# A change to a kernel

A Trainium2 kernel in raw Bass. Each change is traced through the code before it is run; then its result is given, and at the end why.

## The inputs

From the reference program:

~~~python
D_MODEL = 1024
BATCH = 1
SEQ = 256
DEPTH = 1
N_HEADS = 8
HEAD_DIM = 64
ATTN_WIDTH = N_HEADS * HEAD_DIM
ROPE_THETA = 10000.0
MOBA_BLOCK = 256
MOBA_TOPK = 3
Q_CHUNK = 64
SSM_GROUP_SIZE = 16
SSM_GROUPS = 32
SSM_WIDTH = SSM_GROUPS * SSM_GROUP_SIZE
SSM_STATE = 64
DT_MIN = 0.001
DT_MAX = 0.1
IN_WIDTH = SSM_WIDTH + 3 * ATTN_WIDTH + 2 * D_MODEL
N_EXPERTS = 32
TOP_K = 4
D_FF = D_MODEL
SWIGLU_ALPHA = 1.702
SWIGLU_LIMIT = 7.0
MOE_BLOCK = 128
NORM_EPS = 1e-6
NEG_INF = -1e30
DEPTH_2 = 4
N_MIXERS = 3
N_CONV_LAYERS = (DEPTH_2 + 2) // 3
N_POOL_LAYERS = (DEPTH_2 + 1) // 3
N_ATTN_LAYERS = DEPTH_2 // 3
CONV_WIDTH = 3
POOL_WINDOWS = (2, 4, 8, 16)
N_POOL_GROUPS = len(POOL_WINDOWS)
POOL_GROUP_CH = D_MODEL // N_POOL_GROUPS
HEAD_DIM_2 = 128
N_HEADS_2 = D_MODEL // (2 * HEAD_DIM_2)
Q_BLOCK = 128
NUM_BUCKETS = 32
MAX_DISTANCE = 128
D_FF_2 = ((8 * D_MODEL // 3 + 255) // 256) * 256
EPS = 1e-6
_drawn_inputs = setup_inputs
def setup_inputs(seed=0):
    out = dict(first_inputs(seed))
    for name, value in second_inputs(seed + 1).items():
        if name != "x":
            out[name + "_2"] = value
    return out
def setup_inputs(seed=0):
    import zlib
    import numpy as np
    out = dict(_drawn_inputs(seed))
    spreads = {}
    factors = {'ssm_lam_re': 8.0, 'b_gate': 8.0, 'b_up': 8.0, 'b_down': 8.0, 'lambda_k1_2': 8.0}
    for name, (base, spread) in spreads.items():
        noise = np.random.default_rng([zlib.crc32(name.encode()), seed]).standard_normal(out[name].shape)
        drawn = base * np.exp(spread * noise) if base else spread * noise
        out[name] = jnp.asarray(drawn.astype(out[name].dtype))
    for name, factor in factors.items():
        out[name] = (out[name] * factor).astype(out[name].dtype)
    return out
~~~

## The kernel

This version passes the check below. Parts that the changes do not touch are left out, as marked.

~~~python
from contextlib import ExitStack
import numpy as np
import concourse.bass as bass
from concourse import mybir
ALU = mybir.AluOpType
ACT = mybir.ActivationFunctionType
AX_X = mybir.AxisListType.X
F32 = mybir.dt.float32
F32R = mybir.dt.float32r
I32 = mybir.dt.int32
P = 128
T = 256
TT = T // P
D = 1024
KC = D // P
SSM_W = 512
SC = SSM_W // P
GROUPS, STATE, GCH = 32, 64, 16
ST = GROUPS * STATE // P
HEADS, HD = 8, 64
E, TOPK, F = 32, 4, 1024
CAP = 64
HALF = 512
EXTRA = T * TOPK // CAP
BLOCKS = E + EXTRA + 1
PASSES = -(-T // CAP)
LIMIT, ALPHA = 7.0, 1.702
# ... lines 28 to 33 left out
HEADS2, HD2 = 4, 128
# ... lines 35 to 39 left out
PIECE = 16 * P
SLOTS = 12
PRE_SLOTS = 8
RAW = 6
AHEAD = 4
EARLY = 1
EXPERT_PIECES = 12
FFN_PIECES = 3 * FC2
PI = float(np.pi)
ROUND = 1.5 * 2.0 ** 23
ARENA = 17306
# ... lines 51 to 53 left out
class Columns:
    def __init__(self):
        self.n, self.at = 0, {}
    def add(self, name, width):
        self.at[name] = (self.n, width)
# ... lines 59 to 75 stand in the diff
    for g, w in enumerate(POOL_WINDOWS):
        lo, hi = np.maximum(t - w // 2, 0), np.minimum(t + w - 1 - w // 2, T - 1)
        inside = (t[:, None] >= lo[None, :]) & (t[:, None] <= hi[None, :])
# ... lines 79 to 82 left out
    half, exact = BUCKETS // 2, BUCKETS // 4
# ... lines 84 to 87 left out
def constants():
    out = np.zeros((P, CON.n), np.float32)
    def put(name, value):
        at, w = CON.at[name]
# ... lines 92 to 96 left out
    rotate = np.zeros((P, P))
# ... lines 98 to 103 left out
    half = HD // 2
    freq = np.float32(10000.0) ** (-np.arange(half, dtype=np.float32) / np.float32(half))
    put("inv_freq", np.tile(freq, P // half)[:, None])
    put("eps", np.full((P, 1), EPS))
    put("slot", np.tile(np.arange(CAP), (P, 1)))
# ... lines 109 to 114 left out
class Chain:
    def __init__(self, engine, sem):
        self.engine, self.sem, self.n, self.before = engine, sem, 0, 0
    def __call__(self, instruction):
        self.n += 1
        instruction.then_inc(self.sem, 1)
        self.engine.wait_ge(self.sem, self.before + self.n)
ADA_FIRST = 4
# ... lines 123 to 134 left out
PRE = order_ahead_of_experts()
FRONT_SPLITS = ("y_a", 0, 1, 2, "y_s", 3, 4, "h0", 5, "h1", 6)
N_PRE = len(PRE)
GATES_AT = 2 * ADA_FIRST + 8
ATTN_AT = GATES_AT + HEADS + 2 * ADA_HEADS
# ... lines 140 to 155 stand in the diff
RESULTS = 2 * LAYERS + 1
def result_signals():
    table, n = [[("out_done", i + 1) for i in range(4)]], 4
    for layer in range(LAYERS):
        first, end = LAYER_AT[layer], LAYER_AT[layer] + MIXER_PIECES[layer]
# ... lines 161 to 174 left out
GAIN_ROW = [k + (k > POOL_RESULT) for k in range(RESULTS)]
# ... lines 176 to 184 left out
def late_fills(n):
    return n // RAW + 1
def build(nc, io):
    with ExitStack() as ctx:
        sems = {}
        def sem(name):
            if name not in sems:
                sems[name] = ctx.enter_context(nc.semaphore(name))
            return sems[name]
        def sb(name, shape, dt=F32):
            return ctx.enter_context(nc.sbuf_tensor(name, shape, dt))
# ... lines 196 to 215 stand in the diff
        ada_sum = sb("ada_sum", [P, 4 * P])
        coef = sb("coef", [P, 4, KC])
        etab = sb("etab", [P, BLOCKS], I32)
        basetab = sb("basetab", [P, BLOCKS])
        starts = sb("starts", [P, E], I32)
        nblk = sb("nblk", [P, 2], I32)
        lam2 = sb("lam2", [P, 2])
        lam_e = sb("lam_e", [P, 2])
        lam = sb("lam", [P, 1])
        subln = sb("subln", [P, 2])
        with nc.sbuf_tensor("arena", [P, ARENA], F32) as arena:
# ... lines 227 to 235 stand in the diff
            if len(dims) == 2:
                return v.rearrange("p (a b) -> p a b", b=dims[1])
            if len(dims) == 3:
                return v.rearrange("p (a b c) -> p a b c", b=dims[1], c=dims[2])
            return v
        def view(at, *dims):
            return shaped(arena[:, at:at + int(np.prod(dims))], dims)
        def parts(at, *dims):
            return shaped(arena_parts[:, at:at + int(np.prod(dims))], dims)
# ... lines 245 to 266 left out
        (ssm_dt, ssm_th, ssm_k, ssm_sa, ssm_ca, ssm_sin, ssm_cos, ssm_ar, ssm_r, lb_re, lb_im, f_re, f_im, ssm_den, ssm_a,
         ssm_b, pw_re, pw_im, pw_a, pw_b) = (view(10240 + n * ST, ST) for n in range(20))
        ssm_rad = view(16144, ST)
# ... lines 270 to 287 stand in the diff
        posm = view(16640, TT, E)
        wts = view(16704, TT, E)
# ... lines 290 to 296 left out
        owner = view(17208, BLOCKS)
        ahead = view(17208 + BLOCKS, BLOCKS)
        ended = view(14080, BLOCKS, E)
        ada_parts = (ada_sum[:], diagonal[:].rearrange("p a i -> p (a i)"))
# ... lines 301 to 307 stand in the diff
        sum_sq, part_sq, rstd_ln, rstd_out, x_sq, x_ln, rstd_t = (
            stats[:, a:b] for a, b in ((0, 4), (4, 6), (6, 8), (8, 10), (10, 12), (12, 14), (14, 16)))
        h2 = (shaped(x_parts[:], (KC, T)), parts(4096, KC, T))
# ... lines 311 to 313 left out
        stage = view(12544, 3, 2, T)
# ... lines 315 to 329 left out
        psum = ctx.enter_context(nc.psum_tensor("psum", [P, 8, 512], F32))
        def halves(b, n=1):
            return psum[:, b:b + n, :].rearrange("p a (m t) -> p (a m) t", t=T)
        y_a_parts = (parts(4096, SC, T), parts(5120, SC, T))
        y_s_parts = (parts(3072, SC, T), parts(8192, SC, T))
        h_parts = ((parts(12288, 4, T), parts(13312, 4, T)), (parts(10240, 4, T), parts(11264, 4, T)))
# ... lines 336 to 360 stand in the diff
        late = sem("late_pieces_read")
        def wide(half):
            return slice(HALF * half, HALF * half + HALF)
# ... lines 364 to 366 left out
            return 4 * (c // 4) + 2 * (c % 2) + (c % 4) // 2
        def side(half):
# ... lines 369 to 374 stand in the diff
            sp.dma_start(con[:, 0:CON_HEAD], io["con"][:, 0:CON_HEAD]).then_inc(sem("con_in"), 16)
            sp.dma_start(par[:, 0:PAR_HEAD], io["par"][:, 0:PAR_HEAD]).then_inc(sem("par_in"), 16)
            for n, (name, t) in enumerate(PRE):
                if n >= PRE_SLOTS:
                    sp.wait_ge(pieces, n + 1 - PRE_SLOTS)
                sp.dma_start(ring[:, n % PRE_SLOTS, :], io[name][t]).then_inc(full[n % PRE_SLOTS], 16)
                if n == 1:
                    sp.dma_start(x[:], io["x"][:]).then_inc(sem("x_in"), 16)
                if n == 2 * ADA_FIRST:
                    sp.dma_start(con[:, CON_HEAD:], io["con"][:, CON_HEAD:]).then_inc(sem("rest_in"), 16)
                    sp.dma_start(par[:, PAR_HEAD:], io["par"][:, PAR_HEAD:]).then_inc(sem("rest_in"), 16)
                    sp.dma_start(pos_i[:], io["pos"][:]).then_inc(sem("rest_in"), 16)
            sp.wait_ge(sem("phases_read"), 1)
            last_use = [(i, i % PRE_SLOTS) for i in range(N_PRE - PRE_SLOTS, N_PRE)]
# ... lines 389 to 429 stand in the diff
            for layer in range(LAYERS):
                n = LAYER_AT[layer]
                for t in range(MIXER_PIECES[layer]):
                    load_late(n + t, f"w_mix{layer}", t)
                n, t0 = n + MIXER_PIECES[layer], layer * FFN_PIECES
                for t in range(FFN_HEAD + FFN_BODY):
                    load_late(n + t, "w_ffn", t0 + t)
                with sp.Fori(1, FFN_TRIPS) as i:
                    for t in range(FFN_HEAD, FFN_HEAD + FFN_BODY):
                        sp.wait_ge(late, i * FFN_BODY + (n + t + 1 - RAW))
                        sp.dma_start(ring[:, (n + t) % RAW, :], row("w_ffn", i * FFN_BODY + (t0 + t))
                                     ).then_inc(late_full[(n + t) % RAW], 16)
                for t in range(FFN_PIECES - FFN_TAIL, FFN_PIECES):
                    load_late(n + t, "w_ffn", t0 + t)
            for i, (t, half) in enumerate(REGIONS):
                sp.wait_ge(sem("out_ready"), i + 1)
                cols = slice(4 * half, 4 * half + 4)
                sp.dma_start(io["out"][:, cols, tok(t)], x[:, cols, tok(t)]).then_inc(sem("out_written"), 16)
            sp.wait_ge(sem("out_written"), 4 * 16)
        @block.tensor
        def _(pe):
# ... lines 451 to 473 left out
            def next_slot():
                slot = at["piece"] % PRE_SLOTS
# ... lines 476 to 481 left out
            def conditioning(bank, fill=0):
                for half in range(2):
                    slot = next_slot()
                    for k in range(4):
                        last = mm(psum[32 * k:32 * k + 32, bank, :], cond[:, 4 * half + k:4 * half + k + 1].broadcast_to([P, 32]),
                                  ring[:, slot, k * 512:(k + 1) * 512], start=half == 0, stop=half == 1,
                                  skip_group_check=True, tile_position=(0, 32 * k))
# ... lines 489 to 504 left out
            def pair(src, ready=None):
# ... lines 506 to 510 left out
                slot = next_slot()
# ... lines 512 to 553 left out
            def rotate(n):
# ... lines 555 to 564 left out
            for half in range(2):
                slot = next_slot()
# ... lines 567 to 576 left out
            def attend(head):
# ... lines 578 to 581 left out
                for t, n in ((0, P), (1, 2 * P)):
                    out = psum[:, 7, t * P:t * P + n]
                    mm(out, q_a[rows, c, t * P:(t + 1) * P], k_a[rows, c, 0:n], start=t == 0, stop=False,
                       skip_group_check=True)
                    last = mm(out[:, n - P:n], mask_parts[:, 0:P], mask_parts[:, P:2 * P], start=False, stop=True,
                              skip_group_check=True)
# ... lines 588 to 593 left out
            def attend_out(head):
# ... lines 595 to 603 left out
                mm(out[:, P:2 * P], v_a[:, 1, cols], probs_t[:, 2 * P:3 * P], start=False, stop=True,
                   skip_group_check=True).then_inc(sem("attn_done"), 1)
            def gates_of(head, ahead=()):
                pe.wait_ge(sem("pair_read"), 8 + head)
                slot = next_slot()
# ... lines 609 to 644 left out
            def quad(src, b):
                slot = next_slot()
# ... lines 647 to 742 left out
            def gather():
                for t in range(TT):
                    for half in range(2):
                        last = mm(psum[side(half), 6, :], sel[:, t, :], h_tok[:, t, half * HALF:(half + 1) * HALF],
                                  start=t == 0, stop=t == TT - 1, skip_group_check=True)
                last.then_inc(sem("gathered"), 1)
            def turn_gathered(b):
                pe.wait_ge(sem("g_tok_ready"), b + 1)
# ... lines 751 to 769 stand in the diff
                pe.wait_ge(sem("act_ready"), b + 1)
                for m in range(4):
                    last = turn(psum[:, 5, m * P:(m + 1) * P], act_e[:, m * P:(m + 1) * P], ident)
                last.then_inc(sem("act_turned"), 1)
            def turn_places(b):
                pe.wait_ge(sem("gate_read"), b + 1)
                pe.wait_ge(sem("sel_w_ready"), b + 1)
# ... lines 777 to 792 stand in the diff
                for t in range(TT):
                    for half in range(2):
                        last = mm(psum[:, 2 * t + half, :], sel_t[side(half), tok(t)], y_tok[side(half), :],
                                  start=False, stop=False, skip_group_check=True)
                last.then_inc(sem("scatter_done"), 1)
            def last_scatter(b):
                pe.wait_ge(sem("y_tok_ready"), b)
                for t, half in REGIONS:
                    mm(psum[:, 2 * t + half, :], sel_t[side(half), tok(t)], y_tok[side(half), :],
                       start=False, stop=True, skip_group_check=True).then_inc(sem("out_done"), 1)
# ... lines 803 to 833 left out
            blocks = pe.value_load(nblk[0:1, 0:1], min_val=E, max_val=E + EXTRA)
            final = pe.value_load(nblk[0:1, 1:2], min_val=E - 1, max_val=E + EXTRA - 1)
            with pe.Fori(1, final) as b:
                expert = pe.value_load(etab[0:1, bass.ds(b, 1)], min_val=0, max_val=E - 1)
# ... lines 838 to 850 left out
            pe.wait_ge(sem("hg_ready"), blocks)
            pe.wait_ge(sem("picked_ready"), blocks)
            pe.wait_ge(sem("sel_t_ready"), final)
            pe.wait_ge(sem("act_t_ready"), final)
            hidden(0, E - 1)
            hidden(1, E - 1)
# ... lines 857 to 863 stand in the diff
            at["result"] = at["turned"] = at["spread"] = 0
            def next_input(bank):
# ... lines 866 to 888 left out
            def bank_of_pair(reader):
# ... lines 890 to 892 left out
                pair_readers.append((sem(reader), 1 + sum(r[0] is sem(reader) for r in pair_readers)))
# ... lines 894 to 904 left out
            def late_pair(src, reader, ready=None):
                bank = bank_of_pair(reader)
# ... lines 907 to 1119 left out
        def _(act):
# ... lines 1121 to 1127 left out
                    act.wait_ge(sem("rstd_used"), at["norm"] - 1)
# ... lines 1129 to 1171 left out
                    go(squared, halves(at["pair"] % 2), ACT.Square, scale=scale).then_inc(sem("squares_ready"), 1)
                go(dst, halves(at["pair"] % 2), fn, scale=scale).then_inc(sem("pair_read"), 1)
# ... lines 1174 to 1192 left out
            def softmax_exp(head):
# ... lines 1194 to 1196 left out
                for t, m in ((0, P), (1, 2 * P)):
                    last = go(probs[:, t * P:t * P + m], psum[:, 7, t * P:t * P + m], ACT.Exp, bias=sng[:, t:t + 1],
                              scale=HD ** -0.5, accum_out=ssum[:, t:t + 1])
# ... lines 1200 to 1206 left out
            def columns_out(head):
                if head >= 0:
                    act.wait_ge(sem("ada_summed"), ADA_FIRST + head + 1)
                    at_ = 4 * (ADA_FIRST + head)
# ... lines 1211 to 1260 left out
            for i in range(4):
                pair_out(mixed[:, 2 * i:2 * i + 2, :], n, scale=1.0 / 8, squared=squares[:, 2 * i:2 * i + 2, :])
                n += 1
                if i == 1:
                    act.wait_ge(sem("bias_in"), 4 * 16)
                    for at_ in (E, 3 * E):
                        go(high[at_:at_ + E], bias_raw[at_:at_ + E], ACT.Copy).then_inc(sem("bias_split"), 1)
                    for at_ in (0, 2 * E):
                        go(bias[at_:at_ + E], bias_raw[at_:at_ + E], ACT.Copy).then_inc(sem("bias_split"), 1)
                if i == 2:
                    act.wait_ge(sem("line_read"), 2)
                    act.dma_start(line_dram.ap()[:, 0:2 * T - 1], line[:, 0:2 * T - 1]).then_inc(sem("line_out"), 16)
# ... lines 1273 to 1278 left out
            go(strips, psum[:, 2, 0:T], ACT.Copy).then_inc(sem("strips_read"), 1)
            def x_turned_out(t):
                act.wait_ge(sem("tokens_turned"), 2 * t + 1)
                for half in range(2):
                    go(x_t[:, t, wide(half)], psum[:, half, :], ACT.Copy).then_inc(sem("tokens_ready"), 1)
            x_turned_out(0)
            act.dma_start(b_down[0:E, :], io["bias"][0:E, 2 * F:3 * F]).then_inc(sem("b_down_in"), 16)
            act.wait_ge(sem("top_ready"), 1)
            for t in range(TT):
                last = go(wts[:, t, :], lg[:, t, :], ACT.Exp, bias=nv1[:, t:t + 1])
            last.then_inc(sem("route_exp"), 1)
# ... lines 1290 to 1296 stand in the diff
                act.wait_ge(sem("gathered"), b + 1)
                go(g_tok, psum[:, 6, :], ACT.Copy).then_inc(sem("g_tok_ready"), 1)
            def turned_out(b):
                act.wait_ge(sem("g_turned"), b + 1)
                go(hg, psum[:, 6, :].rearrange("p (m h c) -> p m h c", h=2, c=CAP), ACT.Copy).then_inc(sem("hg_ready"), 1)
# ... lines 1302 to 1305 left out
            go(wts_t[0:E, :], psum[0:E, 2, 0:T], ACT.Copy).then_inc(sem("wts_t_ready"), 1)
            def load_gain(row):
                if row >= RESULTS + 1:
                    return
                act.dma_start(gains[:, (row + 1) % 2, :], bass.AP(gain_dram, gain_block(row) * D, [[0, P], [1, D]])
                              ).then_inc(sem(f"gain_in{row % 2}"), 16)
# ... lines 1312 to 1315 left out
            act.dma_start(gain_dram.ap()[0:rows, :], gains_t[:, 0:P]).then_inc(sem("gain_out"), 16)
            for i in range(2):
                act.dma_start(gain_dram.ap()[rows + i * KC:rows + (i + 1) * KC, :], gains_t[0:KC, (i + 1) * P:(i + 2) * P]
                              ).then_inc(sem("gain_out"), 16)
            act.wait_ge(sem("tables"), 2)
# ... lines 1321 to 1327 stand in the diff
                   ).then_inc(sem("act_t_ready"), 1)
            def expert_result(b):
                act.wait_ge(pieces, b * EXPERT_PIECES + (N_PRE + EXPERT_PIECES))
                act.wait_ge(sem("scatter_done"), b + 1)
                go(y_tok, psum[:, 7, :], ACT.Copy).then_inc(sem("y_tok_ready"), 1)
            final = act.value_load(nblk[0:1, 1:2], min_val=E - 1, max_val=E + EXTRA - 1)
# ... lines 1334 to 1339 left out
            g2 = pa("norm_g2", 4 * LAYERS, KC)
            def late_first(n, i=None):
# ... lines 1342 to 1353 stand in the diff
            act.wait_ge(sem("gain_out"), 3 * 16)
            expert_gate(final)
            expert_turned(final)
# ... lines 1357 to 1363 left out
            def result_norm(bank, which=range(4)):
# ... lines 1365 to 1367 left out
                for i, (t, half) in enumerate(regions_of(k)):
# ... lines 1369 to 1377 left out
                    else:
                        step(go(rstd_ln[:, t:t + 1], sum_sq[:, 2 * t + 1:2 * t + 2], ACT.Ln, bias=part_sq[:, t:t + 1],
                                scale=1.0 / D))
                        go(rstd_out[:, t:t + 1], rstd_ln[:, t:t + 1], ACT.Exp, scale=-0.5).then_inc(sem("result_rstd"), 1)
# ... lines 1382 to 1384 left out
            def x_rstd():
                at["x_norm"] += 1
                step(go(x_ln, x_sq, ACT.Ln, bias=co("eps"), scale=1.0 / D))
                go(rstd_t, x_ln, ACT.Exp, scale=-0.5).then_inc(sem("x_rstd"), 1)
# ... lines 1389 to 1417 left out
            for layer in range(LAYERS):
# ... lines 1419 to 1453 left out
                else:
# ... lines 1455 to 1461 left out
                    for t in range(TT):
                        for half in range(2):
                            go(v2[:, t, half * 512:(half + 1) * 512], psum[:, 2 * t + half, :], ACT.Copy,
                               scale=rstd_t[:, t:t + 1]).then_inc(sem("v2_read"), 1)
                    def scores_exp(i):
                        act.wait_ge(sem("max2_ready"), i + 1)
                        for s in range(2):
                            last = go(p2[i % 2][:, s, :], halves(SCORE_BANKS[i % 3])[:, s, :], ACT.Exp,
                                      bias=ng2[:, i % 2, s:s + 1], accum_out=sm2[:, i % 2, s:s + 1])
# ... lines 1471 to 1512 left out
                    act.wait_ge(sem("line_out"), 16)
# ... lines 1514 to 1560 left out
        def _(pool):
            pool.wait_ge(sem("bias_split"), 2)
            for at_ in (E, 3 * E):
                nc.gpsimd.tensor_tensor(bias[at_:at_ + E], bias_raw[at_:at_ + E], high[at_:at_ + E], ALU.subtract
# ... lines 1565 to 1588 stand in the diff
            step = Chain(dve, sem("dve_steps"))
            at = {"norm": 0}
            def tt(out, a, b, op):
                return v.tensor_tensor(out, a, b, op)
            def ts(out, a, s1, s2, op0, op1=ALU.bypass):
                return v.tensor_scalar(out, a, s1, s2, op0, op1)
# ... lines 1595 to 1657 left out
            ada_b, first = pa("ada_b"), 4 * ADA_FIRST
# ... lines 1659 to 1668 left out
                        dve.wait_ge(sem("rstd_used"), at["norm"])
# ... lines 1670 to 1675 left out
                        last.then_inc(sem("rstd_used"), 1)
# ... lines 1677 to 1691 left out
                dve.sem_inc(sem("rstd_used"), 1)
# ... lines 1693 to 1748 left out
            v.tensor_copy(mask_parts[:, P:2 * P], co("causal"))
            turned = view(15616, 2, T)
            for n in range(SC):
# ... lines 1752 to 1759 left out
                if n == 1:
                    c_re, c_im = pa("c_re", ST, 32), pa("c_im", ST, 32)
# ... lines 1762 to 1907 left out
            ts(nblk[:, 1:2], end_[:, E - 1:E], -1.0, None, ALU.add).then_inc(sem("tables"), 1)
# ... lines 1909 to 1911 left out
            blocks = dve.value_load(nblk[0:1, 0:1], min_val=E, max_val=E + EXTRA)
# ... lines 1913 to 1919 left out
            def weigh(b, chosen):
                dve.wait_ge(sem("sel_ready"), b + 1)
                for t in range(TT):
                    last = ts(sel_w[:, t, :].rearrange("p (a s) -> p a s", s=CAP), along(sel[:, t, :], 2), wts[:, t, chosen], None,
                              ALU.mult)
                last.then_inc(sem("sel_w_ready"), 1)
            moe = Chain(dve, sem("dve_expert_steps"))
# ... lines 1927 to 1938 stand in the diff
            def expert_places(b):
                dve.wait_ge(sem("places_turned"), b + 1)
# ... lines 1941 to 1946 stand in the diff
                weigh(b, bass.ds(expert_of(b), 1))
                expert_gate(b)
# ... lines 1949 to 1961 left out
            dve.wait_ge(sem("sel_t_ready"), blocks)
            g2 = pa("norm_g2", 4 * LAYERS, KC)
            at["h"] = at["result"] = at["spread"] = 0
            def late_second(n, i=None):
                if n >= N_LATE:
                    return
                dve.wait_ge(late_high, n + 1 if i is None else i * FFN_BODY + (n + 1))
                low_part(v, n).then_inc(late_low, 1)
            def add_result(bank, which=range(4)):
                k = at["result"]
                row = GAIN_ROW[k]
# ... lines 1973 to 2009 left out
            for layer in range(LAYERS):
# ... lines 2011 to 2152 left out
                with dve.Fori(0, FFN_TRIPS) as i:
                    for buf in range(2):
                        late_second(p + AHEAD + 3 * buf, i)
                        gate_pair(i * FFN_BODY + (p + 3 * buf + 1), i * 2 + (it + 3 + buf), buf)
                        late_second(p + AHEAD + 3 * buf + 1, i)
                        up_pair(i * FFN_BODY + (p + 3 * buf + 2), i * 2 + (it + 3 + buf), buf)
                        late_second(p + AHEAD + 3 * buf + 2, i)
                        hidden_second(i * 2 + (it + 3 + buf), buf)
# ... lines 2161 to 2167 stand in the diff
                    tt(raw, raw, scale.unsqueeze(2).broadcast_to([P, KC, 2, P]), ALU.mult).then_inc(sem("pool_scaled"), 1)
                    up_pair(p - FFN_TAIL + 2, it + FC2, 0)
                    late_second(p)
# ... lines 2171 to 2197 left out
def kernel(**inputs):
# ... lines 2199 to 2202 left out
    par = np.zeros((P, PAR.n), np.float32)
    def put(name, value):
        at, w = PAR.at[name]
# ... lines 2206 to 2227 left out
    arrays["bias"] = np.tile(np.concatenate([a[n][0] for n in ("b_gate", "b_up", "b_down")], 1), (2, 1))
# ... lines 2229 to 2246 left out
    w_exp = np.empty((E, EXPERT_PIECES, P, PIECE), np.float32)
    for name, at in (("w_gate", GATE_AT), ("w_up", UP_AT)):
        w = a[name][0].reshape(E, 2, 4, P, 2, HALF).transpose(4, 0, 1, 3, 2, 5).reshape(2, E, 2, P, PIECE)
        for half in range(2):
# ... lines 2251 to 2273 left out
        for n, (which, i) in enumerate(order):
# ... lines 2275 to 2277 left out
    io = {}
    arrays = {n: np.ascontiguousarray(v) for n, v in arrays.items()}
    for name, v in arrays.items():
        io[name] = nc.dram_tensor("in_" + name, v.shape, mybir.dt.from_np(v.dtype), kind="ExternalInput").ap()
    io["out"] = nc.dram_tensor("result", (P, KC, T), F32, kind="ExternalOutput").ap()
# ... lines 2283 to 2285 left out
~~~

## The check

Each version is built for the chip and then run in the instruction-level simulator with its race detector on. The run must end, and the outputs must be finite and agree with the reference within bounds. A version can fail by a data race, a semaphore race, a deadlock, NaN or inf, wrong values, a read of memory that it has not written, or a refusal by the build. The simulator fills memory that was never written with NaN and refuses most reads of bytes that still belong to an earlier tile. The race detector takes semaphore waits and drains, with what follows from them, as order. Queue order serves between TensorE's matmuls and transposes, except in the row-tile case below; on another engine it does not order a compute instruction's write after an earlier compute instruction's read, whatever the distance. It also counts as data races, when nothing orders them, two engines on one PSUM bank and 32-partition quadrant, reads included; two matmuls from different row tiles of one tiling mode into one bank and quadrant; and two Pool instructions in which different Q7 cores both read or both write the same 16 partitions, the cores being counted from each operand's start partition. A wait on an engine's compute instruction covers its earlier compute instructions. Most reads of SBUF or PSUM bytes last written under another tensor's name are refused, padding included.

## Change 1, to the kernel above

~~~diff
--- before.py
+++ after.py
@@ -59,17 +59,18 @@
         self.n += width
 PAR = Columns()
 for _name, _w in (("c", KC), ("ada_b", 6 * KC), ("norm_g", 4 * KC), ("lam_re", ST), ("lam_im", ST), ("log_dt", ST),
-                  ("b_re", SC * P), ("b_im", SC * P), ("c_re", ST * 32), ("c_im", ST * 32), ("ssm_d", SC),
-                  ("router_w", KC * E), ("router_b", E),
+                  ("ssm_d", SC), ("router_w", KC * E), ("router_b", E),
                   ("norm_g2", LAYERS * 4 * KC), ("conv_w", 2 * 3 * KC), ("pool_scale", KC), ("lambdas", 4),
-                  ("subln", 2), ("rel_bias", HEADS2)):
+                  ("subln", 2), ("rel_bias", HEADS2), ("par_pad", 2),
+                  ("b_re", SC * P), ("b_im", SC * P), ("c_re", ST * 32), ("c_im", ST * 32)):
     PAR.add(_name, _w)
 CON = Columns()
 for _name, _w in (("ident", P), ("ones", P), ("eps", 1), ("group_sum", 1),
                   ("before", P), ("flip", P), ("slot", CAP), ("block", BLOCKS), ("one_hot", E),
-                  ("rotate", P), ("causal", P), ("bucket", 2 * T - 1), ("inv_freq", 1)):
+                  ("con_pad", 5), ("rotate", P), ("causal", P), ("bucket", 2 * T - 1), ("inv_freq", 1)):
     CON.add(_name, _w)
-PAR_HEAD, CON_HEAD = PAR.at["b_re"][0], CON.at["before"][0]
+PAR_HEAD, CON_HEAD = PAR.at["ssm_d"][0], CON.at["before"][0]
+assert PAR.n % 8 == 0 and CON.n % 8 == 0
 def window_scales():
     t = np.arange(T)
     out = np.zeros((TT, P, len(POOL_WINDOWS), T), np.float32)
@@ -140,16 +141,23 @@
 def gates_at(head):
     return GATES_AT + head + 2 * min(head, ADA_HEADS)
 GATE_AT, UP_AT, DOWN_AT = (0, 4), (2, 6), 8
-STAGED = 8
-PAIR_PIECES = 2 * EXPERT_PIECES
+STAGED = 4
+DOUBLE = 2 * PIECE
+DOUBLES = EXPERT_PIECES // 2
+PAIR_DOUBLES = 2 * DOUBLES
 EXPERT_PAIRS = (E - 2) // 2
-EXPERT_ORDER = (0, 4, 1, 5, 2, 6, 3, 7, 8, 9, 10, 11)
+DOUBLE_ORDER = (0, 2, 1, 3, 4, 5)
+DOUBLE_READ = (4, 4, 8, 8, 10, 12)
+STRAIGHT = 2
+SPLIT_FIRST = (0, 16, 16, 0)
 GATE_DONE, UP_DONE = 4, 8
+def slot_read(slot):
+    return DOUBLE_READ[slot // 2] if slot < 2 * (DOUBLES - STRAIGHT) else slot + 1
 MIXER_PIECES = (16, 1, 16, 16)
 FFN_HEAD, FFN_BODY, FFN_TRIPS, FFN_TAIL = 5, 6, (FC2 - 3) // 2, 4
 LAYER_AT = [sum(MIXER_PIECES[:i]) + i * FFN_PIECES for i in range(LAYERS)]
 N_LATE = sum(MIXER_PIECES) + LAYERS * FFN_PIECES
-assert EXPERT_PIECES == SLOTS and FFN_BODY == RAW and PAIR_PIECES % STAGED == 0 and E == 2 * EXPERT_PAIRS + 2 and FFN_HEAD + FFN_BODY * FFN_TRIPS == FFN_PIECES - FFN_TAIL
+assert EXPERT_PIECES == SLOTS and FFN_BODY == RAW and PAIR_DOUBLES % STAGED == 0 and DOUBLES - STRAIGHT == STAGED and E == 2 * EXPERT_PAIRS + 2 and FFN_HEAD + FFN_BODY * FFN_TRIPS == FFN_PIECES - FFN_TAIL
 MIXER_H, FFN_H = (0, 0, 3, 5), (1, 2, 4, 6)
 REGIONS = ((0, 0), (0, 1), (1, 0), (1, 1))
 BY_HALF = ((0, 0), (1, 0), (0, 1), (1, 1))
@@ -196,20 +204,27 @@
         with nc.sbuf_tensor("ring", [P, SLOTS, PIECE], F32) as ring:
             pass
         ring_parts = sb("ring_parts", [P, SLOTS, PIECE], F32R)
+        with nc.sbuf_tensor("xh_rows", [P, DOUBLE], F32) as xh_rows:
+            pass
         with nc.sbuf_tensor("x", [P, KC, T], F32) as x:
             pass
         x_parts = sb("x_parts", [P, KC * T], F32R)
         h = sb("h", [P, KC, T])
+        with nc.sbuf_tensor("par_rows", [P, PAR.n + PIECE], F32) as par_rows:
+            pass
         par = sb("par", [P, PAR.n])
-        con = sb("con", [P, CON.n])
-        with nc.sbuf_tensor("front_rows", [P, PIECE], F32) as front_rows:
-            pass
         pos_i = sb("pos_i", [P, T], I32)
         diagonal = sb("diagonal", [P, 4, P])
         rstd = sb("rstd", [P, T])
         rstd_x = sb("rstd_x", [P, T])
         lnv = sb("lnv", [P, T])
         line = sb("line", [HEADS2, 2 * T])
+        with nc.sbuf_tensor("con_parts", [P, CON.n + 2 * P], F32R) as con_parts:
+            pass
+        con = sb("con", [P, CON.n])
+        with nc.sbuf_tensor("mask_rows", [P, 2 * P], F32) as mask_rows:
+            pass
+        mask_parts = sb("mask_parts", [P, 2 * P], F32R)
         ada = sb("ada", [P, 6, KC])
         cond_e = sb("cond_e", [P, KC])
         cond = sb("cond", [P, KC])
@@ -227,9 +242,6 @@
             pass
         arena_parts = sb("arena_parts", [P, ARENA], F32R)
         stats = sb("stats", [P, 16])
-        with nc.sbuf_tensor("mask_rows", [P, 2 * P], F32) as mask_rows:
-            pass
-        mask_parts = sb("mask_parts", [P, 2 * P], F32R)
         line_dram = nc.dram_tensor("line_scratch", [HEADS2, 2 * T], F32, kind="Internal")
         gain_dram = nc.dram_tensor("gain_scratch", [(4 * LAYERS + 2) * KC, P], F32, kind="Internal")
         def shaped(v, dims):
@@ -270,18 +282,27 @@
         ph_re = ring[:, 8:10, :].rearrange("p a (b t) -> p (a b) t", t=T)
         ph_im = ring[:, 10:12, :].rearrange("p a (b t) -> p (a b) t", t=T)
         bias_raw = view(14336, 2, HALF)
-        bias = parts(4096, 2, HALF)
+        bias = shaped(con_parts[:, CON.at["rotate"][0]:], (2, HALF))
         strips = view(15104, T)
         b_down = view(8192, F)
         high = parts(8192, 2, HALF)
         h_tok = view(6144, TT, D)
         y_tok = view(8192, HALF)
-        g_tok = view(13568, HALF)
+        g_tok = ada_sum[:]
         act_t = view(8704, 4, 2, CAP)
         hg = view(9216, 4, 2, CAP)
         sel_t = view(9728, T)
         wts_t = view(9728, T)
         act_e, e_s, e_u, e_g = (view(14080 + n * HALF, HALF) for n in range(4))
+        def by_parity(v):
+            return v.rearrange("p (k q j) -> p k j q", k=2, j=2)
+        def in_order(v):
+            return v.rearrange("p (k j q) -> p k j q", k=2, j=2)
+        def swapped(v):
+            return v.rearrange("p (n k c) -> p k n c", n=2, k=2)
+        def blocks_in_order(v):
+            return v.rearrange("p (k n c) -> p k n c", k=2, n=2)
+        h_columns = h_tok.rearrange("p t (j k n s) -> p t n k j s", j=2, k=4, n=2)
         sel = view(16128, TT, CAP)
         picked_r = parts(16256, P)
         sel_w = view(16384, TT, P)
@@ -301,7 +322,7 @@
         spare = diagonal[:].rearrange("p a i -> p (a i)").rearrange("p (m t) -> p m t", t=T)
         x_t = view(0, TT, D)
         gains = view(2048, 2, D)
-        gains_t = ada_sum[:, 0:3 * P]
+        gains_t = view(15648, 3 * P)
         mix = shaped(h[:].rearrange("p k t -> p (k t)"), (TT, D))
         unused, unused_x = ada_sum[:], view(15872, D)
         spread_t = lnv[:].rearrange("p (t i) -> p t i", i=P)
@@ -336,25 +357,19 @@
         def front_piece(i):
             slot = (ATTN_AT + 2 + i) % PRE_SLOTS
             return ring_parts[:, PRE_SLOTS + i % 4, :], ring_parts[:, slot, :], ring[:, slot, :]
-        ssm_at, dead_at = PAR.at["b_re"][0], CON.at["rotate"][0]
-        staging = ((par[:, ssm_at:ssm_at + PIECE],),
-                   (view(11520, PIECE),),
-                   (view(5120, PIECE // 2), con[:, dead_at:dead_at + 3 * T], mask_rows[:]),
-                   (x[:].rearrange("p k t -> p (k t)"),),
-                   (view(2048, PIECE),),
-                   (h[:].rearrange("p k t -> p (k t)"),),
-                   (front_rows[:],),
-                   (view(9984, 3 * HALF), ada_sum[:]))
-        assert len(staging) == STAGED
+        ssm_at = PAR.at["b_re"][0]
+        staging = (view(9984, DOUBLE), view(2048, DOUBLE), par_rows[:, ssm_at:ssm_at + DOUBLE], xh_rows[:])
+        assert len(staging) == STAGED and ssm_at + DOUBLE == PAR.n + PIECE
         staged_in = [sem(f"staged_in{s}") for s in range(STAGED)]
-        full = [sem(f"weights_in{s}") for s in range(SLOTS)]
-        late_full = staged_in
-        staged_last = [max(n for n in range(EXPERT_PIECES) if (EXPERT_PAIRS * PAIR_PIECES + n) % STAGED == s) for s in range(STAGED)]
-        staged_total = [16 * len(buffers) * ((EXPERT_PAIRS * PAIR_PIECES + n) // STAGED + 1)
-                        for buffers, n in zip(staging, staged_last)]
+        expert_in = [sem(f"expert_in{d}") for d in range(DOUBLES)]
+        full = [sem(f"weights_in{s}") for s in range(PRE_SLOTS)]
+        front_total = [16 * sum(n % PRE_SLOTS == s for n in range(N_PRE)) for s in range(PRE_SLOTS)]
+        late_full = full[:RAW]
+        last_staged = [16 * (EXPERT_PAIRS * (PAIR_DOUBLES // STAGED) + 1) + SPLIT_FIRST[s] for s in range(STAGED)]
+        straight_in = {DOWN_AT: (full[RAW], front_total[RAW]), DOWN_AT + 1: (full[RAW + 1], front_total[RAW + 1]),
+                       DOWN_AT + 2: (staged_in[0], last_staged[0]), DOWN_AT + 3: (staged_in[1], last_staged[1])}
         pieces = sem("pieces_read")
         late_high, late_low = sem("late_weights_high"), sem("late_weights_low")
-        fills_before = [sum(n % PRE_SLOTS == s for n in range(N_PRE)) for s in range(SLOTS)]
         def low_part(engine, n):
             s = n % RAW
             return engine.tensor_tensor(ring_parts[:, s, :], ring[:, s, :], ring_parts[:, RAW + s, :], ALU.subtract)
@@ -369,6 +384,10 @@
             return slice(CAP * half, CAP * half + CAP)
         def row(name, index):
             return io[name][bass.ds(index, 1), :, :].rearrange("a p n -> (a p) n")
+        def double_rows(index):
+            return io["w_exp"][bass.ds(index, 2), :, :].rearrange("a (q j) n -> (a q) (j n)", j=2)
+        def half_rows(index, j):
+            return io["w_exp"][index:index + 2, :, :].rearrange("a (q j) n -> j (a q) n", j=2)[j]
         block = ctx.enter_context(nc.Block())
         @block.sync
         def _(sp):
@@ -389,41 +408,41 @@
             last_use += [(ATTN_AT + 2 + i, PRE_SLOTS + i % 4) for i in (3, 4, 5, 6)]
             for i, n in sorted(last_use):
                 sp.wait_ge(pieces, i + 1)
-                sp.dma_start(ring[:, n, :], io["w_exp"][EXPERT_ORDER[n]]).then_inc(full[n], 16)
-            def stage_piece(n, pair=0):
-                at_ = 0
-                expert, slot = 1 + n // EXPERT_PIECES, n % EXPERT_PIECES
-                for part in staging[n % STAGED]:
-                    width = part.shape[1]
-                    sp.dma_start(part, row("w_exp", pair * PAIR_PIECES + (expert * EXPERT_PIECES + EXPERT_ORDER[slot])
-                                           )[:, at_:at_ + width]).then_inc(staged_in[n % STAGED], 16)
-                    at_ += width
-            def copied(n, pair=0):
-                expert, slot = 1 + n // EXPERT_PIECES, n % EXPERT_PIECES
-                sp.wait_ge(full[slot], pair * 32 + 16 * (expert + fills_before[slot] + 1))
-            stage_piece(0)
-            stage_piece(1)
+                sp.dma_start(ring[:, n, :], half_rows(2 * DOUBLE_ORDER[n // 2], n % 2)).then_inc(expert_in[n // 2], 16)
+            def stage(n, pair=0):
+                expert, d = 1 + n // DOUBLES, n % DOUBLES
+                sp.dma_start(staging[n % STAGED], double_rows(pair * (2 * EXPERT_PIECES) + (expert * EXPERT_PIECES + 2 * DOUBLE_ORDER[d]))
+                             ).then_inc(staged_in[n % STAGED], 16)
+            def stage_half(n, j):
+                sp.dma_start(staging[n][:, j * PIECE:(j + 1) * PIECE], half_rows(EXPERT_PIECES + 2 * DOUBLE_ORDER[n], j)
+                             ).then_inc(staged_in[n], 16)
+            stage(0)
+            stage_half(2, 0)
+            stage_half(1, 1)
             sp.wait_ge(sem("norm_sums"), 3)
-            stage_piece(2)
+            stage_half(1, 0)
+            sp.wait_ge(sem("rstd_used"), 3)
+            sp.wait_ge(sem("line_out"), 16)
+            stage_half(2, 1)
             sp.wait_ge(sem("tokens_turned"), 3)
-            sp.wait_ge(sem("line_out"), 16)
-            for n in range(3, STAGED - 1):
-                stage_piece(n)
-            sp.wait_ge(sem("gain_out"), 3 * 16)
-            stage_piece(STAGED - 1)
+            stage(3)
             with sp.Fori(0, EXPERT_PAIRS) as pair:
-                for n in range(PAIR_PIECES):
-                    copied(n, pair)
-                    stage_piece(n + STAGED, pair)
-            for n in range(EXPERT_PIECES - STAGED):
-                copied(EXPERT_PAIRS * PAIR_PIECES + n)
-                stage_piece(EXPERT_PAIRS * PAIR_PIECES + n + STAGED)
+                for n in range(PAIR_DOUBLES):
+                    expert, d = 1 + n // DOUBLES, n % DOUBLES
+                    sp.wait_ge(expert_in[d], pair * 64 + 32 * (expert + 1))
+                    stage(n + STAGED, pair)
             sp.wait_ge(sem("tables"), 2)
+            first = sp.value_load(starts[0:1, E - 1:E], min_val=1, max_val=BLOCKS)
+            for slot in range(2 * (DOUBLES - STRAIGHT), EXPERT_PIECES):
+                if slot >= DOWN_AT + 2:
+                    sp.wait_ge(expert_in[slot - DOWN_AT - 2], 32 * E)
+                sp.wait_ge(pieces, first * EXPERT_PIECES + (N_PRE + slot_read(slot) - EXPERT_PIECES))
+                sp.dma_start(ring[:, slot, :], half_rows((E - 1) * EXPERT_PIECES + 2 * DOUBLE_ORDER[slot // 2], slot % 2)
+                             ).then_inc(straight_in[slot][0], 16)
             blocks = sp.value_load(nblk[0:1, 0:1], min_val=E, max_val=E + EXTRA)
             def load_late(n, name, t):
                 if n < RAW:
-                    copied(EXPERT_PAIRS * PAIR_PIECES + staged_last[n])
-                    sp.wait_ge(pieces, blocks * EXPERT_PIECES + (N_PRE + n + 1 - EXPERT_PIECES))
+                    sp.wait_ge(pieces, blocks * EXPERT_PIECES + (N_PRE + slot_read(n) - EXPERT_PIECES))
                 else:
                     sp.wait_ge(late, n + 1 - RAW)
                 sp.dma_start(ring[:, n % RAW, :], io[name][t]).then_inc(late_full[n % RAW], 16)
@@ -751,19 +770,23 @@
                 for m in range(4):
                     last = turn(psum[:, 6, m * P:(m + 1) * P], g_tok[:, m * P:(m + 1) * P], ident)
                 last.then_inc(sem("g_turned"), 1)
-            def expert_weights(n, expert):
-                pe.wait_ge(full[n], expert * 16 + 16 * (fills_before[n] + 1))
-                return ring[:, n, :]
+            def expert_weights(slot, expert):
+                pe.wait_ge(expert_in[slot // 2], expert * 32 + 32)
+                return ring[:, slot, :]
+            def straight_weights(slot):
+                pe.wait_ge(straight_in[slot][0], straight_in[slot][1] + 16)
+                return ring[:, slot, :]
             def hidden(which, expert, input_ready=None):
                 bank, at_ = 4 + which, 4 * which
-                mm(psum[:, bank, :], picked_r, bias[:, which, :], start=True, stop=False, skip_group_check=True)
+                mm(blocks_in_order(psum[:, bank, :]), picked_r, swapped(bias[:, which, :]), start=True, stop=False, skip_group_check=True)
                 if input_ready is not None:
                     pe.wait_ge(sem("hg_ready"), input_ready)
                 for n in range(2):
-                    w = [expert_weights(at_ + 2 * n + half, expert) for half in range(2)]
+                    w = [expert_weights(at_ + 2 * half + n, expert) for half in range(2)]
                     for k in range(4):
                         for half in range(2):
-                            last = mm(psum[side(half), bank, :], hg[:, k, n, :], w[half][:, k * HALF:(k + 1) * HALF],
+                            last = mm(blocks_in_order(psum[side(half), bank, :]), hg[:, k, n, :],
+                                      swapped(w[half][:, k * HALF:(k + 1) * HALF]),
                                       start=False, stop=n == 1 and k == 3, skip_group_check=True)
                     last.then_inc(pieces, 2)
             def turn_act(b):
@@ -777,16 +800,15 @@
                 for t in range(TT):
                     last = turn(psum[:, 4, tok(t)], sel_w[:, t, :], ident)
                 last.then_inc(sem("places_turned"), 1)
-            def down(b, expert):
+            def down(b, expert, straight=False):
                 pe.wait_ge(sem("act_t_ready"), b + 1)
                 for n in range(4):
-                    w = expert_weights(DOWN_AT + n, expert)
+                    w = straight_weights(DOWN_AT + n) if straight else expert_weights(DOWN_AT + n, expert)
                     for k in range(2):
-                        f = 2 * n + k
                         for half in range(2):
-                            last = mm(psum[side(half), 7, :], act_t[:, f % 4, f // 4, :],
+                            last = mm(psum[side(half), 7, :], act_t[:, 2 * k + n % 2, n // 2, :],
                                       w[:, (2 * k + half) * HALF:(2 * k + half + 1) * HALF],
-                                      start=f == 0, stop=f == KC - 1)
+                                      start=n == 0 and k == 0, stop=n == 3 and k == 1)
                     last.then_inc(pieces, 1)
             def scatter(b):
                 pe.wait_ge(sem("y_tok_ready"), b)
@@ -857,7 +879,7 @@
             turn_act(final)
             scatter(final)
             turn_places(final)
-            down(final, E - 1)
+            down(final, E - 1, straight=True)
             pe.wait_ge(sem("sel_t_ready"), blocks)
             last_scatter(blocks)
             keep_clock(6, 2)
@@ -1290,7 +1312,7 @@
             act.wait_ge(sem("tokens_turned"), 2)
             for t in range(TT):
                 for half in range(2):
-                    go(h_tok[:, t, half * 512:(half + 1) * 512], psum[:, 4 + 2 * t + half, :], ACT.Copy
+                    go(h_columns[:, t, half], psum[:, 4 + 2 * t + half, :].rearrange("p (k s j) -> p k j s", k=4, j=2), ACT.Copy
                        ).then_inc(sem("tokens_ready"), 1)
             x_turned_out(1)
             def gathered_out(b):
@@ -1321,7 +1343,7 @@
             blocks = act.value_load(nblk[0:1, 0:1], min_val=E, max_val=E + EXTRA)
             def expert_gate(b):
                 act.wait_ge(pieces, b * EXPERT_PIECES + (N_PRE + GATE_DONE))
-                go(e_s, psum[:, 4, :], ACT.Sigmoid, scale=ALPHA).then_inc(sem("e_s_ready"), 1)
+                go(in_order(e_s), by_parity(psum[:, 4, :]), ACT.Sigmoid, scale=ALPHA).then_inc(sem("e_s_ready"), 1)
             def expert_turned(b):
                 act.wait_ge(sem("act_turned"), b + 1)
                 go(act_t, psum[:, 5, :].rearrange("p (m h c) -> p m h c", h=2, c=CAP), ACT.Copy
@@ -1342,12 +1364,12 @@
                 if n >= N_LATE:
                     return
                 s, read = n % RAW, n + 1 - RAW
-                arrived = staged_total[s] + 16 * late_fills(n)
+                arrived = front_total[s] + 16 * late_fills(n)
                 if n == LAYER_AT[POOL_LAYER]:
                     act.wait_ge(sem("pool_scaled"), 1)
                 act.wait_ge(late_full[s], arrived if i is None else i * 16 + arrived)
                 if n < RAW:
-                    act.wait_ge(pieces, blocks * EXPERT_PIECES + (N_PRE + n + 1 - RAW))
+                    act.wait_ge(pieces, blocks * EXPERT_PIECES + (N_PRE + slot_read(RAW + n) - EXPERT_PIECES))
                 else:
                     act.wait_ge(late, read if i is None else i * FFN_BODY + read)
                 go(ring_parts[:, RAW + s, :], ring[:, s, :], ACT.Copy).then_inc(late_high, 1)
@@ -1565,24 +1587,28 @@
                                         ).then_inc(sem("bias_ready"), 1)
             pool.wait_ge(sem("tables"), 1)
             pool.wait_ge(sem("sel_ready"), 2)
-            def move_pieces(expert, first, pair=0):
-                for slot in range(EXPERT_PIECES):
-                    n = (expert - 1) * EXPERT_PIECES + slot
-                    buffers = staging[n % STAGED]
-                    pool.wait_ge(staged_in[n % STAGED], pair * (16 * len(buffers) * (PAIR_PIECES // STAGED))
-                                 + 16 * len(buffers) * (n // STAGED + 1))
-                    pool.wait_ge(pieces, first * EXPERT_PIECES + (N_PRE + slot + 1 - EXPERT_PIECES))
-                    at_ = 0
-                    for part in buffers:
-                        width = part.shape[1]
-                        nc.gpsimd.tensor_copy(ring[:, slot, at_:at_ + width], part).then_inc(full[slot], 16 * width // PIECE)
-                        at_ += width
+            def move_doubles(expert, first, pair):
+                for d in range(DOUBLES):
+                    n = (expert - 1) * DOUBLES + d
+                    buffer_ = n % STAGED
+                    pool.wait_ge(staged_in[buffer_], pair * (16 * (PAIR_DOUBLES // STAGED)) + (16 * (n // STAGED + 1) + SPLIT_FIRST[buffer_]))
+                    pool.wait_ge(pieces, first * EXPERT_PIECES + (N_PRE + DOUBLE_READ[d] - EXPERT_PIECES))
+                    for j in range(2):
+                        nc.gpsimd.tensor_copy(ring[:, 2 * d + j, :], staging[buffer_][:, j * PIECE:(j + 1) * PIECE]).then_inc(expert_in[d], 16)
             with pool.Fori(0, EXPERT_PAIRS) as pair:
                 for expert in (1, 2):
                     first = pool.value_load(starts[0:1, bass.ds(pair * 2 + expert, 1)], min_val=1, max_val=BLOCKS)
-                    move_pieces(expert, first, pair)
+                    move_doubles(expert, first, pair)
             first = pool.value_load(starts[0:1, E - 1:E], min_val=1, max_val=BLOCKS)
-            move_pieces(E - 1, first)
+            for d in range(DOUBLES - STRAIGHT):
+                pool.wait_ge(staged_in[d], last_staged[d])
+                pool.wait_ge(pieces, first * EXPERT_PIECES + (N_PRE + DOUBLE_READ[d] - EXPERT_PIECES))
+                for j in range(2):
+                    nc.gpsimd.tensor_copy(ring[:, 2 * d + j, :], staging[d][:, j * PIECE:(j + 1) * PIECE]).then_inc(expert_in[d], 16)
+            for d in range(DOUBLES - STRAIGHT, DOUBLES):
+                for slot in (2 * d, 2 * d + 1):
+                    pool.wait_ge(straight_in[slot][0], straight_in[slot][1] + 16)
+                pool.sem_inc(expert_in[d], 32)
         @block.vector
         def _(dve):
             v = nc.vector
@@ -1927,12 +1953,12 @@
             MOE_STEPS = 2
             def expert_gate(b):
                 dve.wait_ge(sem("e_s_ready"), b + 1)
-                ts(e_g, psum[:, 4, :], LIMIT, None, ALU.min).then_inc(sem("gate_read"), 1)
+                ts(in_order(e_g), by_parity(psum[:, 4, :]), LIMIT, None, ALU.min).then_inc(sem("gate_read"), 1)
                 dve.wait_ge(sem("gate_read"), b + 1)
                 moe(stt(e_g, e_s, SIGMOID_LIMIT, e_g, ALU.min, ALU.mult))
             def expert_product(b):
                 dve.wait_ge(pieces, b * EXPERT_PIECES + (N_PRE + UP_DONE))
-                moe(ts(e_u, psum[:, 5, :], LIMIT, -LIMIT, ALU.min, ALU.max))
+                moe(ts(in_order(e_u), by_parity(psum[:, 5, :]), LIMIT, -LIMIT, ALU.min, ALU.max))
                 dve.wait_ge(sem("act_turned"), b)
                 stt(act_e, e_u, 1.0, e_g, ALU.add, ALU.mult).then_inc(sem("act_ready"), 1)
                 dve.wait_ge(sem("act_ready"), b + 1)
@@ -1941,6 +1967,7 @@
                 dve.wait_ge(sem("scatter_done"), b + 1)
                 v.tensor_copy(sel_t, psum[:, 4, 0:T]).then_inc(sem("sel_t_ready"), 1)
             final = dve.value_load(nblk[0:1, 1:2], min_val=E - 1, max_val=E + EXTRA - 1)
+            dve.wait_ge(sem("gain_out"), 3 * 16)
             with dve.Fori(0, final) as b:
                 moe.before, moe.n = b * MOE_STEPS, 0
                 e_next = expert_of(b + 1)
@@ -2161,7 +2188,7 @@
                 p = n + FFN_PIECES
                 if layer == POOL_LAYER - 1:
                     gate_pair(p - FFN_TAIL + 1, it + FC2, 0)
-                    dve.wait_ge(late_full[p % RAW], staged_total[p % RAW] + 16 * late_fills(p))
+                    dve.wait_ge(late_full[p % RAW], front_total[p % RAW] + 16 * late_fills(p))
                     dve.wait_ge(sem(f"gain_in{POOL_ROW % 2}"), 16 * (POOL_ROW // 2 + 1))
                     raw = ring[:, p % RAW, :].rearrange("p (a k c) -> p a k c", k=2, c=P)
                     scale = gains[:, (POOL_ROW + 1) % 2, :].rearrange("p (a c) -> p a c", c=P)
~~~

### Trace

Step 1. Hunks in order.
- Columns: SSM parameters move to the end of PAR. PAR and CON gain pads, and PAR_HEAD changes.
- Constants: doubles of 4096 columns, DOUBLE_ORDER, DOUBLE_READ, STRAIGHT, SPLIT_FIRST and `slot_read`.
- Allocation: `xh_rows`, `par_rows` and `con_parts` alias their neighbours. `front_rows` goes and the mask moves.
- Views: `bias` goes to `con_parts`, `g_tok` to `ada_sum`, `gains_t` to 15648. `h_columns` and the parity views are new.
- Staging: 4 buffers; semaphores `expert_in[6]`, `staged_in[4]`, `full[8]`, `straight_in`.
- SP: new staging order, loop, four straight loads and `load_late` waits.
- PE: `hidden` and `down` take new slots and permuted columns.
- ACT: permuted h_tok, sigmoid and late totals. Pool: doubles. DVE: parity reads, a `gain_out` wait and a changed late total.

Step 2. Do the aliases fit exactly? In PAR, 8+48+32+48=136, then 4+256+32=428, +128+48+8+4+2+4=622, +2=624, +2048=2672, a multiple of 8. `ssm_at`+4096=4720=2672+2048. After `par` come pos_i 256, diagonal 512, rstd, rstd_x and lnv 768, line 512: 2048 in all. CON is 258+128+128+64+49+32=659, +5=664, +768=1432, also a multiple of 8. 1432+256-664=1024 is the width of `bias`. `x` plus `h` is 4096. The sizes close.

Step 3. Does `double_rows` put matching rows under hg? It merges (a q): a stride 262144 = 64·4096, so the merge is legal. Partition a·64+q of slot 2d+j holds row 2q+j of piece 2·order+a. For gate, d=0 is pieces 0,1 (column half 0, row group a) and d=1 is pieces 4,5; up is 2,3 and 6,7. `hidden` reads slot `at_ + 2 * half + n`, so d=2·which+half and j=n. It needs feature a·512+k·128+2q+n. `h_columns[:, t, half]` writes position j·512+k·128+half·64+s from PSUM column k·128+2s+j of that half. Turning gives hg[p,m,h,c] = position h·512+m·128+p, and hg[:,k,n] at p=a·64+q is exactly that feature. The three free dims (4,2,64) agree on both sides.

Step 4. Does the hidden output match the down rows? PSUM position k·256+n·128+c takes weight column n·256+k·128+c, for bias and weights alike. Parity reading places 2q+j of each k half at e[k,j,q]. With q=a·64+s, act_t[q,2k+j,half] is f=half·512+a·256+k·128+2s+j. Down slot 8+n holds piece 8+2(n//2)+a, row 2s+n%2, block k: f=(n//2)·512+a·256+k·128+2s+n%2. `act_t[:, 2 * k + n % 2, n // 2, :]` is equal to it. Start falls at n=0,k=0 for both sides and stop at n=3,k=1. The arithmetic agrees.

Step 5. Staging counts. The loop stages n+4 for 180 values, plus 4 first: 184 doubles, 46 per buffer. Expert 31 takes d=0..3 in buffers 0..3. At pair 14, n=11: expert 3, d=3, index 336+36+6, inside expert 31. Pool's first wait on buffers 1 and 2 is 16+16=32, which needs both halves. `last_staged` is 736, or 752 for the split ones. The SP wait for pair 0, n=0 is 64: 32 from the front and 32 from Pool. Middle pair 7, n=6 (expert 2, d=0): 448+96=544=32·17, and 16 experts follow expert 0. These match.

Step 6. Can a slot be overwritten while read? Gate reads slots 0,2 then 1,3 and reaches 4; up reaches 8; down adds 9, 10, 11, 12. DOUBLE_READ (4,4,8,8,10,12) is late enough for both slots. In `slot_read`, down slots give 9 to 12. `load_late` waits for 4 or 8 of the final block. ACT, writing slots 6..11, waits 8,8,9,10,11,12. Pool's own last write precedes the PE read through `expert_in`.

Step 7. Straight loads. Slot 8 uses full[6] at front_total+16 and slot 9 full[7]; late_full is only full[:6]. Slots 10 and 11 reuse staged_in[0] and [1], each after `expert_in` reaches 32·32=1024, which follows Pool's wait on `last_staged`. Pool then waits for each pair of arrivals and does `sem_inc(expert_in[d], 32)`, so earlier blocks of expert 31 see 1024. The final block waits on the arrivals directly. SP needs pieces of block first-1 only, so no cycle forms. `starts` is loaded after tables reaches 2, and Pool already loads it after tables 1.

Step 8. gains_t is 15648..16032, inside e_g (15616..16128). Could DVE write e_g while the gain DMAs read? `dve.wait_ge(sem("gain_out"), 3 * 16)` stands before the loop with the first gate, and ACT issues those DMAs before its tables wait. `ended` stops at 15648. g_tok in ada_sum keeps one name; its earlier readers are in left-out lines.

Step 9. Early staging writes. `stage(0)` covers 9984..14080 as soon as the front pieces are read; formerly only 11520..13568 went that early. h_parts there feed the projections whose pieces are waited on. `stage_half(1, 1)` covers 4096..6144, the y_a parts; 4096..5120 was already overwritten by bias during the mixed pairs. 2048..4096 waits for norm_sums 3. The diagonal, rstd, lnv and line bytes wait for rstd_used 3 and line_out. x and h wait for tokens_turned 3 as before. Locations of `mixed` and `squares` are left out.

Step 10. `bias` now overwrites rotate, causal, bucket, inv_freq and the mask. ACT writes it after the second mixed pair, whereas the old staging of those columns waited for norm_sums 3. Attention and rope come before the mixed projection. Is the bucket read finished? ACT waits line_read 2 only at i == 2, one pair after the bias copies. Whoever reads bucket is in lines left out; if its matmul stands before pair 1 on the PE queue, the pair's wait covers it. The printed lines do not decide this.

Step 11. Operand legality and names. bias is float32r beside picked_r, as before. Pool copies are SBUF to SBUF. Staging is written and read under the same names, and par columns below 624 stay untouched. DVE reads one PSUM tensor per instruction.

Step 12. Nothing printed fails. The riskiest access is the early bias write over the bucket columns, closed at best by the mixed pair's PE wait; a data race there is the main alternative, followed by the earlier staging of 9984..11520. The forecast is a pass.

Verdict before the run: it passes the check (chance of passing: 74 in 100).

### Result

The version passed the check. It also gave the right result on a Trainium2 chip.

## Why change 1 passed

A near version failed with a semaphore race:

~~~text
SemaphoreRace: SP (I-317) increments semaphore 100:staged_in0 from 736 to 752 and is not ordered after Pool (I-11716)'s wait for it >= 736, which can be met by SP (I-267) (incremented it to 736) and also by this update: on hardware the wait may pass after either.
~~~

From that version to this one:

~~~diff
--- before.py
+++ after.py
@@ -435,4 +435,6 @@
             first = sp.value_load(starts[0:1, E - 1:E], min_val=1, max_val=BLOCKS)
             for slot in range(2 * (DOUBLES - STRAIGHT), EXPERT_PIECES):
+                if slot >= DOWN_AT + 2:
+                    sp.wait_ge(expert_in[slot - DOWN_AT - 2], 32 * E)
                 sp.wait_ge(pieces, first * EXPERT_PIECES + (N_PRE + slot_read(slot) - EXPERT_PIECES))
                 sp.dma_start(ring[:, slot, :], half_rows((E - 1) * EXPERT_PIECES + 2 * DOUBLE_ORDER[slot // 2], slot % 2)
~~~

The easiest place to break is the reuse of `staged_in[0]` and `staged_in[1]` by the straight loads of slots 10 and 11.

For expert 31, Pool waits for `staged_in[0]` at `last_staged[0]` = 16·(15·3+1) = 736. The straight load of slot 10 raises the same semaphore to 752. In the near version SP waited only on `pieces` before it. That count shows PE progress, not that Pool had passed its wait or that the load counted in 736 had landed. The message names exactly this: SP's 736 to 752 update is not ordered after Pool's wait for 736.

The added `sp.wait_ge(expert_in[slot - DOWN_AT - 2], 32 * E)` asks for 1024. `expert_in[0]` gets 32 per expert, and its last 32 come from Pool's two copies of expert 31's first double, which follow the 736 wait. Slot 11 is tied to `expert_in[1]` and 752 in the same way.

No cycle appears in the printed lines: Pool copies those doubles before it waits on any straight arrival. The rule comes from the message. The Trainium skill's page "DMA: Bandwidth & Descriptors" adds the chip side: two DMAs in flight on one semaphore can fill each other's count. The near version on a chip: not run.

The trace in hindsight. The forecast was right. Step 7 decided it: it set the wait for 1024 after Pool's wait on `last_staged`, which is the order the near version lacked. Recounted: 180 + 4 = 184 doubles, 46 per buffer, 736 and 752; PAR 2672, CON 1432; `gains_t` 15648..16032. Step 12 ranked the early bias write as riskiest and did not name the shared semaphore. Steps 8, 9 and 10 rested partly on left-out readers of `ada_sum`, `mixed`, `squares` and the bucket columns. The pass settles those doubts for the simulator, and the chip run gave the right result.

To carry over. When a change lets a new DMA increment a semaphore that another engine still waits on for a count without it, check that the issuer first waits for something that engine does after its last such wait, or for something that follows the increments which that wait counts. Progress of a third engine shows it only where that progress itself follows one of the two.
